# A change to a kernel

A Trainium2 kernel in Tile for eight cores. Each change is traced through the code before it is run; then its result is given, and at the end why.

## The inputs

From the reference program:

~~~python
D_MODEL = 2048
BATCH = 1
SEQ = 1024
DEPTH = 1
CTX_LEN = 256
GRID_W = 64
MIX_WIDTH = D_MODEL
POOL_WIDTH = MIX_WIDTH // 2
SSM_WIDTH = MIX_WIDTH - POOL_WIDTH
POOL_WINDOWS = (2, 4, 8, 16)
POOL_GROUPS = len(POOL_WINDOWS)
POOL_GROUP_W = POOL_WIDTH // POOL_GROUPS
SSM_GROUP_CH = 16
SSM_GROUPS = SSM_WIDTH // SSM_GROUP_CH
SSM_STATE = 64
DT_MIN = 1e-3
DT_MAX = 1e-1
EPS = 1e-6
kernel_name = "hybrid_pool_s5_prefix_dit_block"
_drawn_inputs = setup_float32
def setup_float32(seed: int = 0) -> dict:
    key = jax.random.key(0)
    k = jax.random.split(key, 24)
    nrm = jax.random.normal
    D, G, N, H = D_MODEL, SSM_GROUPS, SSM_STATE, SSM_GROUP_CH
    n_idx = jnp.arange(N, dtype=jnp.float32)
    return {
        "x": nrm(k[0], (BATCH, SEQ, D), jnp.float32),
        "c": nrm(k[1], (BATCH, D), jnp.float32),
        "ctx": nrm(k[2], (BATCH, CTX_LEN, D), jnp.float32),
        "c_ctx": nrm(k[3], (D,), jnp.float32),
        "ada_w": nrm(k[4], (DEPTH, D, 3 * D), jnp.float32) * (0.5 * D ** -0.5),
        "ada_b": 0.01 * nrm(k[5], (DEPTH, 3 * D), jnp.float32),
        "norm_g": 1.0 + 0.01 * nrm(k[6], (DEPTH, D), jnp.float32),
        "in_w": nrm(k[7], (DEPTH, D, 2 * MIX_WIDTH), jnp.float32) * D ** -0.5,
        "pool_w": nrm(k[8], (DEPTH, POOL_GROUPS, POOL_GROUP_W, POOL_GROUP_W), jnp.float32) * POOL_GROUP_W ** -0.5,
        "pool_scale": 1.0 + 0.1 * nrm(k[9], (DEPTH, POOL_WIDTH), jnp.float32),
        "s5_lam_re": -0.5 + 0.01 * nrm(k[10], (DEPTH, 2, G, N), jnp.float32),
        "s5_lam_im": jnp.pi * n_idx + 0.01 * nrm(k[11], (DEPTH, 2, G, N), jnp.float32),
        "s5_log_dt": jax.random.uniform(k[12], (DEPTH, 2, G), jnp.float32,
                                        minval=math.log(DT_MIN), maxval=math.log(DT_MAX)),
        "s5_b_re": nrm(k[13], (DEPTH, 2, G, N, H), jnp.float32) * (2 * H) ** -0.5,
        "s5_b_im": nrm(k[14], (DEPTH, 2, G, N, H), jnp.float32) * (2 * H) ** -0.5,
        "s5_c_re": nrm(k[15], (DEPTH, 2, G, H, N), jnp.float32) * N ** -0.5,
        "s5_c_im": nrm(k[16], (DEPTH, 2, G, H, N), jnp.float32) * N ** -0.5,
        "s5_d": nrm(k[17], (DEPTH, SSM_WIDTH), jnp.float32),
        "glu_w": nrm(k[18], (DEPTH, SSM_WIDTH, 2 * SSM_WIDTH), jnp.float32) * SSM_WIDTH ** -0.5,
        "glu_b": 0.01 * nrm(k[19], (DEPTH, 2 * SSM_WIDTH), jnp.float32),
        "out_w": nrm(k[20], (DEPTH, MIX_WIDTH, D), jnp.float32) * MIX_WIDTH ** -0.5,
        "final_g": 1.0 + 0.01 * nrm(k[21], (D,), jnp.float32),
    }
def setup_float32(seed=0):
    import zlib
    import numpy as np
    out = dict(_drawn_inputs(seed))
    spreads = {}
    factors = {'ctx': 64.0,
     'c_ctx': 64.0,
     'ada_b': 8.0,
     'norm_g': 31.402,
     'pool_scale': 4.068,
     's5_lam_re': 64.0,
     's5_lam_im': 54.392,
     's5_log_dt': 64.0,
     's5_b_re': 64.0,
     's5_b_im': 64.0,
     's5_c_re': 64.0,
     's5_c_im': 64.0,
     'glu_b': 64.0,
     'final_g': 29.898}
    for name, (base, spread) in spreads.items():
        noise = np.random.default_rng([zlib.crc32(name.encode()), seed]).standard_normal(out[name].shape)
        drawn = base * np.exp(spread * noise) if base else spread * noise
        out[name] = __import__('jax').numpy.asarray(drawn.astype(out[name].dtype))
    for name, factor in factors.items():
        out[name] = (out[name] * factor).astype(out[name].dtype)
    return out
def setup_inputs():
    return {k: jnp.asarray(v).astype(jnp.bfloat16) for k, v in setup_float32(0).items()}
~~~

## The kernel

This version passes the check below. Parts that the changes do not touch are left out, as marked.

~~~python
import math
import ml_dtypes
import numpy as np
import concourse.bass as bass
import concourse.tile as tile
from concourse import mybir
from concourse.replica_groups import get_dma_mask_from_physical, logical_to_physical_core_id, CoreAddress
BF = mybir.dt.bfloat16
F32 = mybir.dt.float32
ACT = mybir.ActivationFunctionType
OP = mybir.AluOpType
GROUPS = [list(range(8))]
EPS = 1e-6
MAGIC = 12582912.0
TWO_PI = 6.2831845
def input_shard_spec():
    A = ("core_a", "core_b", "hbm")
    return {
        "x": (None, A, None),
        "ctx": (None, A, None),
        "c": (None, A),
        "c_ctx": (A,),
        "ada_w": (None, A, None),
        "s5_lam_re": (None, None, A, None),
        "s5_lam_im": (None, None, A, None),
        "s5_log_dt": (None, None, A),
        "s5_b_re": (None, None, A, None, None),
        "s5_b_im": (None, None, A, None, None),
        "s5_c_re": (None, None, A, None, None),
        "s5_c_im": (None, None, A, None, None),
        "s5_d": (None, A),
        "out_w": (None, None, A),
    }
def _route(arm, r):
    peer = logical_to_physical_core_id(arm.logical - arm.logical % 8 + r, 0)
    a = CoreAddress.from_physical(peer)
    return a.pnc, a.rid, get_dma_mask_from_physical(arm.pa.phys, peer)
def _engines(arm, r):
    src = logical_to_physical_core_id(arm.logical - arm.logical % 8 + r, 0)
    return bin(get_dma_mask_from_physical(src, arm.pa.phys)).count("1")
def _per_core():
    band = np.zeros((8, 128, 3, 128), np.float32)
# ... lines 43 to 45 left out
        def near(a):
            return (a[None, :] - h <= a[:, None]) & (a[:, None] < a[None, :] + h)
        def cnt(a, n):
            return (np.clip(a + h, 0, n) - np.clip(a - h, 0, n))[None, :]
# ... lines 50 to 53 left out
SHARE = {
    "adaS": "A0", "adaG": "A0", "bpa0": "A0", "adaH": "A1", "bpa1": "A1",
    "w_ps": "W0", "bsaP0": "W0", "w_zz": "W1", "bsaP1": "W1",
    "xa0": "X0", "xa1": "X1", "xa2": "X2", "xa3": "X3",
    "ca": "CA", "ow": "CA", "cn": "CN", "gw": "CN",
    "rt": "R0", "w1": "R0", "v": "R0", "rtu": "R1", "w2": "R1", "m0": "M0", "Vt": "M0", "m1": "M1", "hs": "M1",
    "Qx": "QX", "Qcr": "QC0", "y_sb": "YS", "zt0": "XN", "zt1": "XN", "mA": "QC0", "Qci": "QC1", "zA": "QC1", "DD": "DD", "bp": "DD", "hct": "QT",
    "u_sb": "US", "zs0": "US", "ucT": "UC", "zs1": "UC", "QT": "QT", "xres": "QT", "xr": "XR", "fin": "XR",
    "yT0": "xt0", "yT1": "xt1", "sgm": "xt2", "yg": "xt3", "junk": "J", "m0p": "J", "cr": "CR", "m1p": "XN", "pw": "CR", "xn": "XN", "upc": "A1",
}
ENG = mybir.EngineType
def kernel(tc, ins, outs):
    with tc.manual_schedule(engines={ENG.PE, ENG.Pool, ENG.SP, ENG.DVE, ENG.Activation}):
        _body(tc, ins, outs)
def _body(tc, ins, outs):
    nc = tc.nc
    V, S, G, PE, SY = nc.vector, nc.scalar, nc.gpsimd, nc.tensor, nc.sync
# ... lines 71 to 74 left out
    table = np.concatenate([eq, ep, np.ones((128, 1)), np.full((128, 1), 8.0)], 1).astype(np.float32)
    table_d = nc.inline_tensor(table, "table_c")
    iota_d = nc.inline_tensor(np.tile(np.arange(160), (128, 1)).astype(np.float32), "iota_c")
    ident_d = nc.inline_tensor(np.eye(128).astype(ml_dtypes.bfloat16), "ident_c")
    band_d = nc.inline_tensor(_per_core().astype(ml_dtypes.bfloat16), "band_c")
    with tc.sbuf_pool(name="sb", bufs=1) as sb, tc.psum_pool(name="ps", bufs=8) as pp:
        def T(shape, dt, name, tag=None):
            return sb.tile(shape, dt, name=name, tag=tag or SHARE.get(name, name))
        def edge(inst, dep, kind):
            tc.add_manual_dep(inst.ins, dep.ins.name, mybir.DependencyInfo(kind, mybir.DependencyReason.DATA), reason="issue order")
            return inst
        def after(inst, dep):
            return edge(inst, dep, mybir.DependencyClass.Sync)
        def bank(name, dt=F32):
            return pp.tile([128, 512 if dt == F32 else 1024], dt, name=name, tag="bank")
        xr = T([128, 2048], BF, "xr")
        cr = T([32, 2048], BF, "cr")
        cv = T([128, 2, 2], BF, "cv")
        etab = T([128, 18], F32, "etab")
        iota = T([128, 160], F32, "iota")
        shifts = T([128, 384], BF, "shifts")
        ident = shifts[:, 128:256]
        rowsA = T([40, 128], BF, "rowsA")
        rowsB = T([48, 128], BF, "rowsB")
        ldt = T([8, 2], BF, "ldt")
        adaS = T([128, 2, 2048], BF, "adaS")
        adaH = T([128, 2, 2048], BF, "adaH")
        w_ps = T([128, 16, 2, 128], BF, "w_ps")
        w_zz = T([128, 2, 16, 128], BF, "w_zz")
        w_z = [w_zz[:, z] for z in range(2)]
        Br = T([128, 8, 16], BF, "Br")
        Bi = T([128, 8, 16], BF, "Bi")
        crow = T([128, 2, 128], BF, "crow")
        drow = T([128, 128], BF, "drow")
        ones = T([128, 128], BF, "ones")
        one = T([128, 1], F32, "one")
        hpi = T([128, 1], F32, "hpi")
        warm = T([128, 1], F32, "warm")
        Qxt = T([128, 2, 8, 15, 16], BF, "Qx")
        Qx = [Qxt[:, 0], Qxt[:, 1]]
        xaf = [T([128, 4128], BF, f"xa{j}") for j in range(4)]
        xa = [t[:, 0:4096].rearrange("p (r f) -> p r f", r=8) for t in xaf]
        aw = ins["ada_w"][0].rearrange("(k p) c -> p k c", p=128)
        iw = ins["in_w"][0].rearrange("(k p) c -> p k c", p=128)
        S.dma_start(out=cv[:, :, 0], in_=ins["c"][0].rearrange("(k p) -> p k", p=128))
        S.dma_start(out=cv[:, :, 1], in_=ins["c_ctx"][:].rearrange("(k p) -> p k", p=128))
        SY.dma_start(out=xr[:], in_=ins["x"][0])
        G.memset(one[:], 1.0)
        G.memset(rowsA[:], 0.0)
        G.memset(shifts[:, 0:128], 0.0)
        G.memset(shifts[:, 256:384], 0.0)
        SY.dma_start(out=ident, in_=ident_d[:])
        SY.dma_start(out=rowsA[0:8, :].rearrange("g (d n) -> g d n", d=2), in_=ins["s5_lam_re"][0].rearrange("d g n -> g d n"))
        SY.dma_start(out=rowsA[8:16, :].rearrange("g (d n) -> g d n", d=2), in_=ins["s5_lam_im"][0].rearrange("d g n -> g d n"))
        SY.dma_start(out=ldt[:], in_=ins["s5_log_dt"][0].rearrange("d g -> g d"))
        SY.dma_start(out=adaS[:], in_=aw[:, :, 2048:4096])
        SY.dma_start(out=etab[:], in_=table_d[:])
        SY.dma_start(out=adaH[:], in_=aw[:, :, 0:2048])
        SY.dma_start(out=rowsB[0:16, :], in_=ins["norm_g"][0].rearrange("(j p) -> j p", p=128))
        SY.dma_start(out=rowsB[16:48, :], in_=ins["ada_b"][0, 0:4096].rearrange("(j p) -> j p", p=128))
        pid = SY.partition_id()
        G.memset(ones[:], 1.0)
        for t in xaf:
            G.memset(t[:, 4096:4128], 0.0)
        S.activation(out=warm[:], in_=one[:], func=ACT.Sqrt)
        V.memset(hpi[:], math.pi / 2)
        def square_sum(src, n, name):
            junk = T([128, 2048], BF, "junk")
            ss = T([128, 1], F32, name + "_ss")
            S.activation(out=junk[0:n, :], in_=src, func=ACT.Square, accum_out=ss[0:n, :])
            return ss
        def inv_rms(ss, n, name):
            rin = T([128, 1], F32, name + "_rin")
            V.tensor_scalar(out=rin[0:n, :], in0=ss[0:n, :], scalar1=1.0 / 2048, scalar2=EPS, op0=OP.mult, op1=OP.add)
            S.sqrt(out=rin[0:n, :], in_=rin[0:n, :])
            V.reciprocal(out=rin[0:n, :], in_=rin[0:n, :])
            return rin
        V.tensor_copy(out=rowsA[32:40, :].rearrange("g (d n) -> g d n", d=2), in_=ldt[:].unsqueeze(2).broadcast_to([8, 2, 64]))
        b = bank("colp", BF)
        PE.transpose(b[:, 0:40], rowsA[:], ident[0:40, 0:40])
        cols = T([128, 40], F32, "cols")
        V.tensor_copy(out=cols[:], in_=b[:, 0:40])
        xn = T([128, 2048], BF, "xn")
        cn = T([32, 2048], BF, "cn")
        rin = inv_rms(square_sum(xr[:], 128, "rx"), 128, "rx")
        th = T([128, 4], F32, "th")
        cvf = cv[:].rearrange("p a b -> p (a b)")
        S.activation(out=th[:], in_=cvf, func=ACT.Tanh, scale=0.5)
        lre, lim, ldc = cols[:, 0:8], cols[:, 8:16], cols[:, 32:40]
        dt = T([128, 8], F32, "dt")
        S.activation(out=dt[:], in_=ldc, func=ACT.Exp)
        for h in range(4):
            V.tensor_scalar(out=xn[:, 512 * h:512 * h + 512], in0=xr[:, 512 * h:512 * h + 512], scalar1=rin[:], scalar2=None, op0=OP.mult)
        xt = [T([128, 16, 4, 8], BF, f"xt{j}") for j in range(4)]
        ct = T([128, 16, 32], BF, "ct")
        ca = T([128, 8, 16, 32], BF, "ca")
        xtp = []
        for j in range(4):
            b = bank(f"xtp{j}", BF)
            for q in range(4):
                PE.transpose(b[:, 128 * q:128 * q + 128], xn[:, 128 * (4 * j + q):128 * (4 * j + q) + 128], ident)
            xtp.append(b)
        def xt_copy(e, j):
            return e(out=xt[j][:].rearrange("p c k e -> p k c e"), in_=xtp[j][:, 0:512].rearrange("p (k c e) -> p k c e", k=4, c=16))
        xt_copy(S.copy, 0)
        V.tensor_scalar(out=th[:], in0=th[:], scalar1=1.0, scalar2=0.5, op0=OP.add, op1=OP.mult)
        sc = T([128, 2, 2], BF, "sc")
        V.tensor_tensor(out=sc[:].rearrange("p a b -> p (a b)"), in0=th[:], in1=cvf, op=OP.mult)
        ar = T([128, 8], F32, "ar")
        rho = T([128, 8], F32, "rho")
        V.tensor_tensor(out=ar[:], in0=lre, in1=dt[:], op=OP.mult)
        V.tensor_tensor(out=rho[:], in0=lim, in1=dt[:], op=OP.mult)
# ... lines 187 to 189 left out
        tmp8 = T([128, 8], F32, "tmp8")
        eb = etab[:].unsqueeze(1).broadcast_to([128, 8, 18])
        V.tensor_tensor(out=mag[:], in0=ar[:].unsqueeze(2).broadcast_to([128, 8, 18]), in1=eb, op=OP.mult)
        V.tensor_scalar(out=rho[:], in0=rho[:], scalar1=1.0 / (2.0 * math.pi), scalar2=None, op0=OP.mult)
        def frac(eng, out, in_, tmp):
            eng.tensor_scalar(out=tmp, in0=in_, scalar1=MAGIC, scalar2=MAGIC, op0=OP.add, op1=OP.subtract)
            eng.tensor_tensor(out=out, in0=in_, in1=tmp, op=OP.subtract)
        S.activation(out=mag[:], in_=mag[:], func=ACT.Exp)
        frac(V, rho[:], rho[:], tmp8[:])
        V.tensor_tensor(out=ang[:], in0=rho[:].unsqueeze(2).broadcast_to([128, 8, 18]), in1=eb, op=OP.mult)
        frac(V, ang[:], ang[:], tmpa[:])
        absa = T([128, 8, 18], F32, "absa")
        V.scalar_tensor_tensor(out=absa[:], in0=ang[:], scalar=0.25, in1=ang[:], op0=OP.is_gt, op1=OP.subtract)
        shp = T([128, 64], F32, "shp")
        def ada(src, i):
            b = bank(f"ada{i}")
            first = None
            for j in range(16):
                for k in range(2):
                    m = PE.matmul(b[:, 2 * j:2 * j + 2], src[:, k, 128 * j:128 * j + 128], sc[:, k], start=k == 0, stop=k == 1)
                    first = first or m
            return b, first
        def load_ps(j, dep):
            ks = slice(4 * j, 4 * j + 4)
            for w in range(2):
                d = SY.dma_start(out=w_ps[:, ks, w], in_=iw[:, ks, bass.ds(pid * 128 + 1024 * w, 128)])
                if w == 0 and dep is not None:
                    after(d, dep)
        bS, _ = ada(adaS, 0)
        bH, mH = ada(adaH, 1)
        load_ps(0, mH)
        load_ps(1, None)
        SY.dma_start(out=cr[:], in_=ins["ctx"][0])
        V.tensor_copy(out=shp[:, 0:32], in_=bS[:, 0:32])
        sg = T([128, 8, 64], F32, "sg")
        Are = T([128, 8, 18], F32, "Are")
        Aim = T([128, 8, 18], F32, "Aim")
        S.activation(out=Aim[:], in_=ang[:], func=ACT.Sin, scale=TWO_PI)
        S.activation(out=Are[:], in_=absa[:], func=ACT.Sin, scale=-TWO_PI, bias=hpi[:])
        S.copy(out=shp[:, 32:64], in_=bH[:, 0:32])
        S.activation(out=warm[:], in_=one[:], func=ACT.Sqrt)
        V.tensor_tensor(out=Are[:], in0=Are[:], in1=mag[:], op=OP.mult)
        V.tensor_tensor(out=Aim[:], in0=Aim[:], in1=mag[:], op=OP.mult)
        den = T([128, 8], F32, "den")
        t0 = T([128, 8], F32, "t0")
        t1 = T([128, 8], F32, "t1")
        t2 = T([128, 8], F32, "t2")
        fr = T([128, 8], F32, "fr")
        fi = T([128, 8], F32, "fi")
        V.tensor_tensor(out=den[:], in0=lre, in1=lre, op=OP.mult)
        V.tensor_tensor(out=t0[:], in0=lim, in1=lim, op=OP.mult)
        V.tensor_tensor(out=den[:], in0=den[:], in1=t0[:], op=OP.add)
        V.reciprocal(out=den[:], in_=den[:])
        V.tensor_scalar(out=t0[:], in0=Are[:, :, 16], scalar1=-1.0, scalar2=None, op0=OP.add)
        V.tensor_tensor(out=t1[:], in0=t0[:], in1=lre, op=OP.mult)
        V.tensor_tensor(out=t2[:], in0=Aim[:, :, 16], in1=lim, op=OP.mult)
        V.tensor_tensor(out=t1[:], in0=t1[:], in1=t2[:], op=OP.add)
        V.tensor_tensor(out=fr[:], in0=t1[:], in1=den[:], op=OP.mult)
        V.tensor_tensor(out=t1[:], in0=Aim[:, :, 16], in1=lre, op=OP.mult)
        V.tensor_tensor(out=t2[:], in0=t0[:], in1=lim, op=OP.mult)
        V.tensor_tensor(out=t1[:], in0=t1[:], in1=t2[:], op=OP.subtract)
        V.tensor_tensor(out=fi[:], in0=t1[:], in1=den[:], op=OP.mult)
# ... lines 252 to 255 left out
        b = bank("colb", BF)
        PE.transpose(b[:, 0:48], rowsB[:], ident[0:48, 0:48])
        colb = T([128, 48], F32, "colb")
        V.tensor_copy(out=colb[:], in_=b[:, 0:48])
        b = bank("spin")
        for _ in range(9):
            PE.matmul(b[:], ident, xn[:, 0:512], start=True, stop=True)
        Cr = T([128, 8, 16], BF, "Cr")
        Ci = T([128, 8, 16], BF, "Ci")
        nCi = T([128, 8, 16], BF, "nCi")
        mod = T([128, 2, 16, 2], F32, "mod")
        rt = T([128, 8, 160], F32, "rt")
        rtu = T([128, 8, 160], F32, "rtu")
        CT = T([128, 8, 160], BF, "CT")
        ST = T([128, 8, 160], BF, "ST")
        DD = T([128, 8, 16], BF, "DD")
# ... lines 272 to 280 left out
        def outer(e, ta, tb, out, A0, B0, A1, B1, op):
            def ex(a):
                return a.unsqueeze(3).broadcast_to(s4)
            def bx(x):
                return x.unsqueeze(2).broadcast_to(s4)
            e.tensor_tensor(out=ta, in0=ex(A0), in1=bx(B0), op=OP.mult)
            e.tensor_tensor(out=tb, in0=ex(A1), in1=bx(B1), op=OP.mult)
            yield None
            yield e.tensor_tensor(out=out, in0=ta, in1=tb, op=op)
        def xchg(outs_, ins_, sem, pattern, gather):
            cc_.remote_dma_broadcast_einops(outs_, ins_, remote_sem=sem, **{"repeat" if gather else "rearrange": pattern})
            cc_.wait_inc(sem, 16, acquire=[outs_])
        def xkv(k):
            return xa[k // 4].rearrange("p r (c k e) -> p k (r c) e", k=4, e=8)[:, k % 4]
        def modulate(j, n=4, s=0):
            for k in range(4 * j + s, 4 * j + n):
                V.tensor_scalar(out=xkv(k), in0=xkv(k), scalar1=mod[:, 0, k, 0:1], scalar2=mod[:, 1, k, 0:1], op0=OP.mult, op1=OP.add)
        ups = [bank(f"ups{h}") for h in range(4)]
        def proj(j, n=4, s=0):
            for k in range(4 * j + s, 4 * j + n):
                xv = xkv(k)
                for e in range(8):
                    PE.matmul(ups[e // 2][:, 256 * (e % 2):256 * (e % 2) + 256], xv[:, :, e], w_ps[:, k].rearrange("p a b -> p (a b)"), start=k == 0 and e % 2 == 0, stop=k == 15 and e % 2 == 1)
        def spread(i):
            S.copy(out=Qx[i][0:64, :, 0:8], in_=Qc[i][0:64])
            S.copy(out=Qx[i][64:128, :, 7:15], in_=Qc[i][64:128])
        with tc.collective(replica_groups=GROUPS, shared_outs=[sg[:], ca[:]] + xa, sems=6) as cc_:
            def xgather(j):
                xchg(xa[j], xt[j][:].rearrange("p c k e -> p (c k e)"), cc_.sems[2 + j], "R p f -> S p R f", True)
            xgather(0)
            xchg(sg[:], shp[:], cc_.sems[0], "R p f -> S p R f", True)
            G.memset(Qxt[:].rearrange("p a b c d -> p (a b c d)").bitcast(F32), 0.0)
            for d in range(2):
                G.dma_start(out=Br[64 * d:64 * d + 64], in_=ins["s5_b_re"][0, d].rearrange("g n c -> n g c"))
                G.dma_start(out=Bi[64 * d:64 * d + 64], in_=ins["s5_b_im"][0, d].rearrange("g n c -> n g c"))
            gcol, adab = colb[:, 0:16], colb[:, 16:48]
            V.tensor_reduce(out=mod[:].rearrange("p i a b -> p (i a b)"), in_=sg[:].rearrange("p r f -> p f r"), axis=mybir.AxisListType.X, op=OP.add)
            V.tensor_tensor(out=mod[:, 0], in0=mod[:, 0], in1=adab[:, 16:32].unsqueeze(2).broadcast_to([128, 16, 2]), op=OP.add)
            V.tensor_tensor(out=mod[:, 1], in0=mod[:, 1], in1=adab[:, 0:16].unsqueeze(2).broadcast_to([128, 16, 2]), op=OP.add)
            V.scalar_tensor_tensor(out=mod[:, 0], in0=mod[:, 0], scalar=1.0, in1=gcol.unsqueeze(2).broadcast_to([128, 16, 2]), op0=OP.add, op1=OP.mult)
            def mod_t(j, k):
                a = dict(out=xt[j][:, :, k], in_=xtp[j][:, 128 * k:128 * k + 128].rearrange("p (c e) -> p c e", e=8))
                sv, bv = mod[:, 0, 4 * j + k, 0:1], mod[:, 1, 4 * j + k, 0:1]
                return S.activation(func=ACT.Identity, scale=sv, bias=bv, **a)
            for j in range(1, 4):
                for k in range(4):
                    m = mod_t(j, k)
                    if k == 3 and j < 3:
                        load_ps(j + 1, m)
                        if j == 1:
                            SY.dma_start(out=iota[:], in_=iota_d[:])
                xgather(j)
                if j == 1:
                    for i, nm in enumerate(("s5_c_re", "s5_c_im")):
                        G.dma_start(out=crow[:, i].rearrange("p (d n) -> p d n", d=2), in_=ins[nm][0].rearrange("d g h n -> (g h) d n"))
                    G.dma_start(out=drow[:], in_=ins["s5_d"][0].partition_broadcast(128))
            modulate(0)
            proj(0)
            frb, fib = fr[:].unsqueeze(2).broadcast_to(s3), fi[:].unsqueeze(2).broadcast_to(s3)
            V.tensor_tensor(out=bbr[:], in0=Br[:], in1=frb, op=OP.mult)
            V.tensor_tensor(out=u0[:], in0=Bi[:], in1=fib, op=OP.mult)
            V.tensor_tensor(out=bbr[:], in0=bbr[:], in1=u0[:], op=OP.subtract)
            V.tensor_tensor(out=bbi[:], in0=Bi[:], in1=frb, op=OP.mult)
            V.tensor_tensor(out=u0[:], in0=Br[:], in1=fib, op=OP.mult)
            V.tensor_tensor(out=bbi[:], in0=bbi[:], in1=u0[:], op=OP.add)
            c_ss = square_sum(cr[:], 32, "rc")
            qr = outer(V, m0[:], m1[:], Qc[0][:], eQr, bbr[:], eQi, bbi[:], OP.subtract)
            next(qr)
            cin = T([128, 1], F32, "rc_rin")
            V.tensor_scalar(out=cin[0:32, :], in0=c_ss[0:32, :], scalar1=1.0 / 2048, scalar2=EPS, op0=OP.mult, op1=OP.add)
            S.sqrt(out=cin[0:32, :], in_=cin[0:32, :])
            next(qr)
            V.reciprocal(out=cin[0:32, :], in_=cin[0:32, :])
            V.tensor_scalar(out=cn[:], in0=cr[:], scalar1=cin[0:32, :], scalar2=None, op0=OP.mult)
            proj(1)
            b = bank("ctp", BF)
            for q in range(16):
                PE.transpose(b[:, 32 * q:32 * q + 32], cn[:, 128 * q:128 * q + 128], ident[0:32, 0:32])
            cs = [128, 16, 32]
            hct = T(cs, F32, "hct")
            V.tensor_tensor(out=hct[:], in0=b[:, 0:512].rearrange("p (a b) -> p a b", a=16), in1=mod[:, 0, :, 1:2].broadcast_to(cs), op=OP.mult)
            ctl = V.tensor_tensor(out=ct[:], in0=hct[:], in1=mod[:, 1, :, 1:2].broadcast_to(cs), op=OP.add)
            spread(0)
            qi = outer(G, m0p[:], m1p[:], Qc[1][:], eQr, bbi[:], eQi, bbr[:], OP.add)
            next(qi)
            next(qi)
            xchg(ca[:], ct[:], cc_.sems[1], "R p k t -> S p R k t", True)
            G.tensor_tensor(out=rt[:], in0=ang[:, :, 17:18].broadcast_to([128, 8, 160]), in1=iota[:].unsqueeze(1).broadcast_to([128, 8, 160]), op=OP.mult)
            proj(2, 3)
            b = bank("crowp", BF)
            for i in range(2):
                PE.transpose(b[:, 128 * i:128 * i + 128], crow[:, i], ident)
            V.tensor_copy(out=Cr[:].rearrange("p a b -> p (a b)"), in_=b[:, 0:128])
            V.tensor_copy(out=Ci[:].rearrange("p a b -> p (a b)"), in_=b[:, 128:256])
            V.tensor_scalar(out=nCi[:], in0=Ci[:], scalar1=-1.0, scalar2=None, op0=OP.mult)
            V.tensor_copy(out=R8[:], in_=mag[:, :, 17:18].broadcast_to([128, 8, 160]))
            proj(2, 4, 3)
        G.memset(R8[:, :, 0:1], 0.0)
        G.tensor_tensor(out=DD[:], in0=ident[:, 112:128].unsqueeze(1).broadcast_to([128, 8, 16]), in1=drow[:].rearrange("p (g h) -> p g h", g=8), op=OP.mult)
        for Z in (outer(G, m0p[:], m1p[:], Pm[0][:], ePr, Cr[:], ePi, Ci[:], OP.subtract),
                  outer(G, m0p[:], m1p[:], Pm[1][:], ePr, nCi[:], ePi, Cr[:], OP.subtract)):
# ... lines 382 to 385 left out
        V.scalar_tensor_tensor(out=rtu[:], in0=rt[:], scalar=0.25, in1=rt[:], op0=OP.is_gt, op1=OP.subtract)
        S.activation(out=ST[:], in_=rt[:], func=ACT.Sin, scale=TWO_PI)
        S.activation(out=CT[:], in_=rtu[:], func=ACT.Sin, scale=-TWO_PI, bias=hpi[:])
        QT = T([128, 8, 2, 128], BF, "QT")
        for gh in range(2):
            b = bank(f"qtp{gh}", BF)
            for g4 in range(4):
                for i in range(2):
                    o = (g4 * 2 + i) * 128
                    PE.transpose(b[:, o:o + 128], Qc[i][:, 4 * gh + g4].rearrange("p k c -> p (k c)"), ident)
            V.tensor_copy(out=QT[:, 4 * gh:4 * gh + 4].rearrange("p a b c -> p (a b c)"), in_=b[:])
        hc = ca
        proj(3, 2)
        ucp = bank("ucp")
        for k in range(16):
            PE.matmul(ucp[:, 0:256], w_ps[:, k, 1], hc[:, :, k], start=k == 0, stop=k == 15)
        uc = T([128, 8, 32], BF, "uc")
        S.copy(out=uc[:].rearrange("p e (r c) -> p r c e", r=8), in_=ucp[:, 0:256].rearrange("p (r c e) -> p r c e", r=8, e=8))
        proj(3, 3, 2)
        b = bank("uctp", BF)
        for e in range(8):
            PE.transpose(b[0:32, 128 * e:128 * e + 128], uc[:, e], ident)
        ucT = T([32, 8, 8, 16], BF, "ucT")
        V.tensor_copy(out=ucT[:].rearrange("p g k c -> p k g c"), in_=b[0:32, :].rearrange("p (k g c) -> p k g c", k=8, g=8))
        proj(3, 4, 3)
        U = T([128, 8, 160], BF, "U")
        b2 = bank("uctp2", BF)
        for g in range(8):
            PE.transpose(b2[:, 32 * g:32 * g + 32], ucT[:, g].rearrange("p k c -> p (k c)"), ident[0:32, 0:32])
        lag = bank("lag")
        D = T([128, 2, 128], BF, "D")
        def lags(gs_):
            for g in gs_:
                for part, m in ((0, 128), (1, 112)):
                    o = 128 * part + 16 * g
                    for i in range(2):
                        lw = Qx[i][:, g].rearrange("p e c -> p (e c)")[:, 128 * part:128 * part + m]
                        PE.matmul(lag[0:m, o:o + 16], lw, (Cr, nCi)[i][:, g], start=i == 0, stop=i == 1 and part == 1)
                    if part == 0:
                        PE.matmul(lag[:, o:o + 16], ident, DD[:, g], start=False, stop=True)
# ... lines 426 to 430 left out
        S.copy(out=U[:, :, 0:32], in_=b2[:, 0:256].rearrange("p (g c) -> p g c", g=8))
# ... lines 432 to 441 left out
        V.tensor_copy(out=U[:, 0:4, 32:160], in_=b[:, 0:512].rearrange("p (g c) -> p g c", g=4))
        S.copy(out=U[:, 4:8, 32:160], in_=b[:, 512:1024].rearrange("p (g c) -> p g c", g=4))
# ... lines 444 to 448 left out
        fgb = T([128, 256], BF, "fgb")
        pw = T([128, 4, 2, 256], BF, "pw")
        ow = T([128, 16, 256], BF, "ow")
# ... lines 452 to 455 left out
        SY.dma_start(out=band[:].rearrange("p a b -> p (a b)"), in_=band_d[bass.ds(pid, 1)].squeeze(0))
        SY.dma_start(out=rows2[0:16, :], in_=ins["ada_b"][0, 4096:6144].rearrange("(j p) -> j p", p=128))
        SY.dma_start(out=rows2[16:24, :], in_=ins["pool_scale"][0].rearrange("(j p) -> j p", p=128))
        for y in range(2):
            SY.dma_start(out=rows2[24 + 4 * y:28 + 4 * y, :], in_=ins["glu_b"][0, 1024 * y:1024 * y + 1024].rearrange("(j p) -> j p", p=128)[bass.ds(pid, 1), :].broadcast_to([4, 128]))
        SY.dma_start(out=adaG[:], in_=aw[:, :, 4096:6144])
        for y in range(2):
            SY.dma_start(out=gw[:, :, y], in_=ins["glu_w"][0].rearrange("(k p) c -> p k c", p=128)[:, :, bass.ds(pid * 128 + 1024 * y, 128)])
        SY.dma_start(out=pw[:], in_=ins["pool_w"][0].rearrange("q (i p) c -> p q i c", p=128))
        SY.dma_start(out=ow[:], in_=ins["out_w"][0].rearrange("(k p) c -> p k c", p=128))
        SY.dma_start(out=fgb[:], in_=ins["final_g"][bass.ds(pid * 256, 256)].partition_broadcast(128))
        Vt = T([128, 2, 8, 160], BF, "Vt")
        R8v = R8[:].rearrange("p a b -> p (a b)")
        def summaries(gh):
            for g in range(4 * gh, 4 * gh + 4):
                b = bank(f"vps{g}")
                for i in range(2):
                    o = 160 * i
                    PE.matmul(b[0:64, o:o + 160], QT[:, g, i, 0:64], U[:, g, :], start=True, stop=True)
                    PE.matmul(b[64:128, o:o + 32], QT[:, g, i, 64:128], U[:, g, 31::-1], start=True, stop=True)
                    PE.matmul(b[64:128, o + 32:o + 160], QT[:, g, i, 64:128], U[:, g, 159:31:-1], start=True, stop=True)
                (V.tensor_copy if g in (1, 3) else S.copy)(out=Vt[:, :, g, :], in_=b[:, 0:320].rearrange("p (i c) -> p i c", i=2))
# ... lines 478 to 481 left out
        def half4(gh):
            return slice(4 * gh, 4 * gh + 4)
        def rotate(src, gh, e, parts):
            q = half4(gh)
            for p in parts:
                if p == 0:
                    e.tensor_tensor(out=w1[:, :, q], in0=src[:, :, q], in1=CT[:, q].unsqueeze(1).broadcast_to([128, 2, 4, 160]), op=OP.mult)
                else:
                    e.tensor_tensor(out=w2[:, p - 1, q], in0=src[:, 2 - p, q], in1=ST[:, q], op=OP.mult)
        def pre_add(gh):
            q = half4(gh)
            V.tensor_tensor(out=w1[:, 0, q], in0=w1[:, 0, q], in1=w2[:, 0, q], op=OP.add)
            V.tensor_tensor(out=w1[:, 1, q], in0=w1[:, 1, q], in1=w2[:, 1, q], op=OP.subtract)
        def scan(gh):
            q = half4(gh)
            for i in range(2):
                V.tensor_tensor_scan(out=gs[:, i, q].rearrange("p a b -> p (a b)"), data0=R8v[:, 640 * gh:640 * gh + 640],
                                     data1=w1[:, i, q].rearrange("p a b -> p (a b)"), initial=0.0, op0=OP.mult, op1=OP.add)
        def states(gh):
            q = half4(gh)
            for i, op in ((0, OP.subtract), (1, OP.add)):
                V.tensor_tensor(out=hs[0:64, i, q], in0=w1[0:64, i, q, 31:159], in1=w2[0:64, i, q, 31:159], op=op)
                V.tensor_tensor(out=hs[64:128, i, q], in0=w1[64:128, i, q, 158:30:-1], in1=w2[64:128, i, q, 158:30:-1], op=op)
        y_sb = T([128, 8, 8, 16], BF, "y_sb")
        def readout(gh):
            b = bank(f"yps{gh}")
            n = 0
            for g4 in range(4):
                g = 4 * gh + g4
                o = b[:, 128 * g4:128 * g4 + 128]
                for lw, rw in ((U[:, g, 32:160], TT[:, :, g]), (hs[:, 0, g], Pm[0][:, g].rearrange("p k c -> p (k c)")), (hs[:, 1, g], Pm[1][:, g].rearrange("p k c -> p (k c)"))):
                    PE.matmul(o, lw, rw, start=n == 0, stop=n == 11)
                    n += 1
            S.activation(out=y_sb[:, :, 4 * gh:4 * gh + 4, :].rearrange("p k g h -> p g k h"),
                         in_=b[:].rearrange("p (g k h) -> p g k h", g=4, k=8), func=ACT.Gelu_apprx_tanh)
        zs = [T([128, 1024], BF, f"zs{z}") for z in range(2)]
        def z_part(z, ks=range(16), acc=None):
            acc = acc or [bank(f"zp{z}{h}") for h in range(2)]
            for k in ks:
                for h in range(2):
                    PE.matmul(acc[h][:], w_z[z][:, k], xkv(k)[:, 64 * h:64 * h + 64], start=k == 0, stop=k == 15)
            return acc
        def z_silu(z, acc):
            zt = T([128, 2, 512], F32, f"zt{z}")
            for h in range(2):
                S.activation(out=zt[:, h], in_=acc[h][:], func=ACT.Tanh, scale=0.5)
                V.scalar_tensor_tensor(out=zs[z][:, 512 * h:512 * h + 512], in0=zt[:, h], scalar=1.0, in1=acc[h][:], op0=OP.add, op1=OP.mult)
# ... lines 529 to 541 left out
        S.copy(out=D[:, 0], in_=lag[:, 0:128])
        S.copy(out=D[0:112, 1], in_=lag[0:112, 128:256])
# ... lines 544 to 551 left out
        TT = T([128, 8, 8, 16], BF, "TT")
# ... lines 553 to 564 left out
        S.copy(out=rsT, in_=b[:])
# ... lines 566 to 579 left out
        S.copy(out=gp[:], in_=b[:, 0:16])
# ... lines 581 to 583 left out
        S.copy(out=cols2[:], in_=b[:, 0:32])
        hb = T([128, 1], F32, "hb")
        S.mul(out=hb[:], in_=cols2[:, 28:29], mul=0.5)
        S.activation(out=warm[:], in_=one[:], func=ACT.Gelu_apprx_tanh)
        gg = T([128, 8, 16], F32, "gg")
        xres = T([128, 8, 256], BF, "xres")
# ... lines 590 to 593 left out
        with tc.collective(replica_groups=GROUPS, shared_outs=[zA[:], xres[:], gg[:], mA[:]] + [t[:] for t in ya + bpa], sems=8) as cc_:
# ... lines 595 to 599 left out
            del z0p
            xchg(zA[:], zs[0][:].rearrange("p (s t) -> p s t", s=8), cc_.sems[0], "R p S t -> S p R t", False)
            readout(1)
            readout(0)
# ... lines 604 to 606 left out
            for e in range(8):
                PE.transpose(b[:, 128 * e:128 * e + 128], y_sb[:, e].rearrange("p g h -> p (g h)"), ident)
            for h in range(2):
                (V.tensor_copy if h else S.copy)(out=yT[h][:].rearrange("p (c e) -> p e c", e=8), in_=b[:].rearrange("p (e c) -> p e c", e=8)[:, :, 64 * h:64 * h + 64])
            for h in range(2):
                xchg(ya[h][:], yT[h][:], cc_.sems[4 + h], "R p f -> S p R f", True)
            bp = T([128, 8, 128], BF, "bp")
            pbk = [bank(f"pbk{h}") for h in range(2)]
# ... lines 615 to 621 left out
            for h in range(2):
                xchg(bpa[h][:], bp[:, 4 * h:4 * h + 4], cc_.sems[6 + h], "R p k t -> S p R k t", True)
        gcl = T([128, 16], F32, "gcl")
        V.tensor_reduce(out=gcl[:], in_=gg[:].rearrange("p r f -> p f r"), axis=mybir.AxisListType.X, op=OP.add)
        V.tensor_tensor(out=gcl[:], in0=gcl[:], in1=cols2[:, 0:16], op=OP.add)
        vpid = nc.s_assert_within(V.partition_id(), min_val=0, max_val=7)
        gdg = T([128, 2, 128], BF, "gdg")
        for i in range(2):
            V.tensor_scalar(out=gdg[:, i], in0=ident, scalar1=gcl[:, bass.ds(2 * vpid + i, 1)], scalar2=None, op0=OP.mult)
        z_part(1, range(3, 16), z1p)
        z_silu(1, z1p)
        del z1p
        b = bank("gbc")
        PE.matmul(b[:, 0:256], ones[:], gdg[:].rearrange("p a b -> p (a b)"), start=True, stop=True)
        gbc = T([128, 2, 256], BF, "gbc_sb")
        V.tensor_scalar(out=gbc[:, 0], in0=b[:, 0:256], scalar1=0.5, scalar2=None, op0=OP.mult)
        V.tensor_scalar(out=gbc[:, 1], in0=b[:, 0:256], scalar1=0.25, scalar2=None, op0=OP.mult)
        for h in range(2):
            V.tensor_tensor(out=ow[:, 8 * h:8 * h + 8], in0=ow[:, 8 * h:8 * h + 8], in1=gbc[:, h:h + 1].broadcast_to([128, 8, 256]), op=OP.mult)
        recv = [t[:].rearrange("p (i r f) -> p i r f", i=2, r=8) for t in xaf]
        fin = T([128, 8, 258], BF, "fin")
        v = T([128, 4, 256], F32, "v")
        vj = T([128, 256], BF, "vj")
        sst = T([128, 8], F32, "sst")
        eps = T([128, 1], F32, "eps")
        V.memset(eps[:], EPS)
        ops = {}
        def out_mm(r, ks):
            if r not in ops:
                ops[r] = bank(f"ops{r}")
            b = ops[r]
            for k in ks:
                lw = bpa[k // 4][:, r, k % 4] if k < 8 else bsa[r // 2][:, k - 8, 128 * (r % 2):128 * (r % 2) + 128]
                PE.matmul(b[:, 0:256], lw, ow[:, k], start=k == 0, stop=k == 15)
        def out_block(r):
            b = ops.pop(r)
            vr = v[:, r % 4]
            V.tensor_tensor(out=vr, in0=b[:, 0:256], in1=xres[:, r], op=OP.add)
            S.activation(out=vj[:], in_=vr, func=ACT.Square, accum_out=sst[:, r:r + 1])
            S.copy(out=fin[:, r, 256:257], in_=sst[:, r:r + 1])
            S.activation(out=fin[:, r, 257:258], in_=fin[:, r, 256:257], func=ACT.Identity, scale=-1.0, bias=sst[:, r:r + 1])
            G.tensor_tensor(out=fin[:, r, 0:256], in0=vr, in1=fgb[:], op=OP.mult)
        def send(r):
            rv = recv[r // 2][:, r % 2]
            for arm in tc.SwitchCoreId([mybir.EngineType.Pool], n=128):
                pnc, rid, mask = _route(arm, 0)
                cc_.remote_dma(rv[:, arm.logical % 8], fin[:, r], remote_sem=cc_.sems[r], pid=pnc, routing_id=rid, dma_engine_mask=mask)
                if arm.logical % 8 == 0:
                    cc_.wait_inc(cc_.sems[r], sum(_engines(arm, c) for c in range(8)), acquire=[rv])
        rs = T([128, 8], F32, "rs")
        def finish(r):
            rv = recv[r // 2][:, r % 2]
            o = rs[:, r:r + 1]
            V.tensor_reduce(out=o, in_=rv[:, :, 256:258], axis=mybir.AxisListType.XY, op=OP.add)
            S.activation(out=o, in_=o, func=ACT.Sqrt, scale=1.0 / 2048, bias=eps[:])
        def scale(r):
            rv = recv[r // 2][:, r % 2]
            V.reciprocal(out=rs[:, r:r + 1], in_=rs[:, r:r + 1])
            n = 2 if r == 7 else 1
            for h in range(n):
                c = slice(8 // n * h, 8 // n * (h + 1))
                V.tensor_scalar(out=rv[:, c, 0:256], in0=rv[:, c, 0:256], scalar1=rs[:, r:r + 1], scalar2=None, op0=OP.mult)
                for arm in tc.SwitchCoreId([ENG.SP], n=128):
                    if arm.logical % 8 == 0:
                        SY.dma_start(out=outs[0][0, 128 * r:128 * r + 128].rearrange("t (q f) -> t q f", q=8)[:, c], in_=rv[:, c, 0:256])
        bs = [T([128, 256], BF, f"bs{q}") for q in range(4)]
        bsaP = [T([128, 2, 8, 256], BF, f"bsaP{i}") for i in range(2)]
        bsa = [bsaP[q // 2][:, q % 2] for q in range(4)]
        for rv in recv:
            G.memset(rv[:, :, :, 256:258], 1.0)
        with tc.collective(replica_groups=GROUPS, shared_outs=bsa + recv, sems=12) as cc_:
            for h in range(2):
                gb = [bank(f"glu{h}{y}") for y in range(2)]
# ... lines 695 to 698 left out
                yg = T([128, 512], BF, "yg")
                S.activation(out=sgm[:], in_=gb[1][:], func=ACT.Tanh, scale=0.5, bias=hb[:])
                V.scalar_tensor_tensor(out=yg[:], in0=gb[0][:], scalar=cols2[:, 24:25], in1=zs[1][:, 512 * h:512 * h + 512], op0=OP.add, op1=OP.mult)
                for q in range(2):
                    V.scalar_tensor_tensor(out=bs[2 * h + q][:], in0=sgm[:, 256 * q:256 * q + 256], scalar=1.0, in1=yg[:, 256 * q:256 * q + 256], op0=OP.add, op1=OP.mult)
                    xchg(bsa[2 * h + q], bs[2 * h + q][:], cc_.sems[8 + 2 * h + q], "R p f -> S p R f", True)
            S.activation(out=warm[:], in_=one[:], func=ACT.Sqrt)
            for r in range(8):
                if 2 < r < 7:
                    finish(r - 2)
                if r == 0:
                    out_mm(0, range(8))
                    out_mm(1, range(8))
                out_mm(r, range(8 if r < 2 else 0, 16))
                out_block(r)
                send(r)
                if 2 < r:
                    scale(r - 2)
                if r == 6:
                    finish(5)
                for e in {2: [0], 7: [6, 7]}.get(r, []):
                    finish(e)
                    scale(e)
~~~

## The check

Each version is built for the chip and then run in the instruction-level simulator with its race detector on. The run must end, and the outputs must be finite and agree with the reference within bounds. A version can fail by a data race, a semaphore race, a deadlock, NaN or inf, wrong values, a read of memory that it has not written, or a refusal by the build. The simulator fills memory that was never written with NaN and refuses most reads of bytes that still belong to an earlier tile. Tile gives a tile its slot at its first write; tiles of one tag take their slots in the order in which the code first writes them, while other ready work may be reordered; a deadlock over slots is found when the kernel is built.

## Change 1, to the kernel above

~~~diff
--- before.py
+++ after.py
@@ -11,6 +11,7 @@
 OP = mybir.AluOpType
 GROUPS = [list(range(8))]
 EPS = 1e-6
+RMS = 2048.0 ** -0.5
 MAGIC = 12582912.0
 TWO_PI = 6.2831845
 def input_shard_spec():
@@ -109,6 +110,7 @@
         ones = T([128, 128], BF, "ones")
         one = T([128, 1], F32, "one")
         hpi = T([128, 1], F32, "hpi")
+        eps = T([128, 1], F32, "eps")
         warm = T([128, 1], F32, "warm")
         Qxt = T([128, 2, 8, 15, 16], BF, "Qx")
         Qx = [Qxt[:, 0], Qxt[:, 1]]
@@ -119,34 +121,34 @@
         S.dma_start(out=cv[:, :, 0], in_=ins["c"][0].rearrange("(k p) -> p k", p=128))
         S.dma_start(out=cv[:, :, 1], in_=ins["c_ctx"][:].rearrange("(k p) -> p k", p=128))
         SY.dma_start(out=xr[:], in_=ins["x"][0])
+        G.memset(rowsA[:], 0.0)
         G.memset(one[:], 1.0)
-        G.memset(rowsA[:], 0.0)
-        G.memset(shifts[:, 0:128], 0.0)
-        G.memset(shifts[:, 256:384], 0.0)
         SY.dma_start(out=ident, in_=ident_d[:])
-        SY.dma_start(out=rowsA[0:8, :].rearrange("g (d n) -> g d n", d=2), in_=ins["s5_lam_re"][0].rearrange("d g n -> g d n"))
-        SY.dma_start(out=rowsA[8:16, :].rearrange("g (d n) -> g d n", d=2), in_=ins["s5_lam_im"][0].rearrange("d g n -> g d n"))
-        SY.dma_start(out=ldt[:], in_=ins["s5_log_dt"][0].rearrange("d g -> g d"))
         SY.dma_start(out=adaS[:], in_=aw[:, :, 2048:4096])
-        SY.dma_start(out=etab[:], in_=table_d[:])
+        S.dma_start(out=rowsA[0:8, :].rearrange("g (d n) -> g d n", d=2), in_=ins["s5_lam_re"][0].rearrange("d g n -> g d n"))
+        S.dma_start(out=rowsA[8:16, :].rearrange("g (d n) -> g d n", d=2), in_=ins["s5_lam_im"][0].rearrange("d g n -> g d n"))
+        G.dma_start(out=ldt[:], in_=ins["s5_log_dt"][0].rearrange("d g -> g d"))
+        G.dma_start(out=etab[:], in_=table_d[:])
         SY.dma_start(out=adaH[:], in_=aw[:, :, 0:2048])
         SY.dma_start(out=rowsB[0:16, :], in_=ins["norm_g"][0].rearrange("(j p) -> j p", p=128))
         SY.dma_start(out=rowsB[16:48, :], in_=ins["ada_b"][0, 0:4096].rearrange("(j p) -> j p", p=128))
+        G.memset(shifts[:, 0:128], 0.0)
+        G.memset(shifts[:, 256:384], 0.0)
         pid = SY.partition_id()
         G.memset(ones[:], 1.0)
         for t in xaf:
             G.memset(t[:, 4096:4128], 0.0)
         S.activation(out=warm[:], in_=one[:], func=ACT.Sqrt)
         V.memset(hpi[:], math.pi / 2)
+        V.memset(eps[:], EPS)
         def square_sum(src, n, name):
             junk = T([128, 2048], BF, "junk")
             ss = T([128, 1], F32, name + "_ss")
-            S.activation(out=junk[0:n, :], in_=src, func=ACT.Square, accum_out=ss[0:n, :])
+            S.activation(out=junk[0:n, :], in_=src, func=ACT.Square, scale=RMS, accum_out=ss[0:n, :])
             return ss
         def inv_rms(ss, n, name):
             rin = T([128, 1], F32, name + "_rin")
-            V.tensor_scalar(out=rin[0:n, :], in0=ss[0:n, :], scalar1=1.0 / 2048, scalar2=EPS, op0=OP.mult, op1=OP.add)
-            S.sqrt(out=rin[0:n, :], in_=rin[0:n, :])
+            S.activation(out=rin[0:n, :], in_=ss[0:n, :], func=ACT.Sqrt, bias=eps[0:n, :])
             V.reciprocal(out=rin[0:n, :], in_=rin[0:n, :])
             return rin
         V.tensor_copy(out=rowsA[32:40, :].rearrange("g (d n) -> g d n", d=2), in_=ldt[:].unsqueeze(2).broadcast_to([8, 2, 64]))
@@ -219,7 +221,6 @@
         bH, mH = ada(adaH, 1)
         load_ps(0, mH)
         load_ps(1, None)
-        SY.dma_start(out=cr[:], in_=ins["ctx"][0])
         V.tensor_copy(out=shp[:, 0:32], in_=bS[:, 0:32])
         sg = T([128, 8, 64], F32, "sg")
         Are = T([128, 8, 18], F32, "Are")
@@ -227,6 +228,7 @@
         S.activation(out=Aim[:], in_=ang[:], func=ACT.Sin, scale=TWO_PI)
         S.activation(out=Are[:], in_=absa[:], func=ACT.Sin, scale=-TWO_PI, bias=hpi[:])
         S.copy(out=shp[:, 32:64], in_=bH[:, 0:32])
+        xt_copy(S.copy, 1)
         S.activation(out=warm[:], in_=one[:], func=ACT.Sqrt)
         V.tensor_tensor(out=Are[:], in0=Are[:], in1=mag[:], op=OP.mult)
         V.tensor_tensor(out=Aim[:], in0=Aim[:], in1=mag[:], op=OP.mult)
@@ -309,6 +311,7 @@
                 xchg(xa[j], xt[j][:].rearrange("p c k e -> p (c k e)"), cc_.sems[2 + j], "R p f -> S p R f", True)
             xgather(0)
             xchg(sg[:], shp[:], cc_.sems[0], "R p f -> S p R f", True)
+            xgather(1)
             G.memset(Qxt[:].rearrange("p a b c d -> p (a b c d)").bitcast(F32), 0.0)
             for d in range(2):
                 G.dma_start(out=Br[64 * d:64 * d + 64], in_=ins["s5_b_re"][0, d].rearrange("g n c -> n g c"))
@@ -317,20 +320,21 @@
             V.tensor_reduce(out=mod[:].rearrange("p i a b -> p (i a b)"), in_=sg[:].rearrange("p r f -> p f r"), axis=mybir.AxisListType.X, op=OP.add)
             V.tensor_tensor(out=mod[:, 0], in0=mod[:, 0], in1=adab[:, 16:32].unsqueeze(2).broadcast_to([128, 16, 2]), op=OP.add)
             V.tensor_tensor(out=mod[:, 1], in0=mod[:, 1], in1=adab[:, 0:16].unsqueeze(2).broadcast_to([128, 16, 2]), op=OP.add)
-            V.scalar_tensor_tensor(out=mod[:, 0], in0=mod[:, 0], scalar=1.0, in1=gcol.unsqueeze(2).broadcast_to([128, 16, 2]), op0=OP.add, op1=OP.mult)
+            mlast = V.scalar_tensor_tensor(out=mod[:, 0], in0=mod[:, 0], scalar=1.0, in1=gcol.unsqueeze(2).broadcast_to([128, 16, 2]), op0=OP.add, op1=OP.mult)
             def mod_t(j, k):
                 a = dict(out=xt[j][:, :, k], in_=xtp[j][:, 128 * k:128 * k + 128].rearrange("p (c e) -> p c e", e=8))
                 sv, bv = mod[:, 0, 4 * j + k, 0:1], mod[:, 1, 4 * j + k, 0:1]
                 return S.activation(func=ACT.Identity, scale=sv, bias=bv, **a)
-            for j in range(1, 4):
+            load_ps(2, mlast)
+            SY.dma_start(out=cr[:], in_=ins["ctx"][0])
+            SY.dma_start(out=iota[:], in_=iota_d[:])
+            for j in range(2, 4):
                 for k in range(4):
                     m = mod_t(j, k)
-                    if k == 3 and j < 3:
-                        load_ps(j + 1, m)
-                        if j == 1:
-                            SY.dma_start(out=iota[:], in_=iota_d[:])
+                if j == 2:
+                    load_ps(3, m)
                 xgather(j)
-                if j == 1:
+                if j == 2:
                     for i, nm in enumerate(("s5_c_re", "s5_c_im")):
                         G.dma_start(out=crow[:, i].rearrange("p (d n) -> p d n", d=2), in_=ins[nm][0].rearrange("d g h n -> (g h) d n"))
                     G.dma_start(out=drow[:], in_=ins["s5_d"][0].partition_broadcast(128))
@@ -343,16 +347,17 @@
             V.tensor_tensor(out=bbi[:], in0=Bi[:], in1=frb, op=OP.mult)
             V.tensor_tensor(out=u0[:], in0=Br[:], in1=fib, op=OP.mult)
             V.tensor_tensor(out=bbi[:], in0=bbi[:], in1=u0[:], op=OP.add)
+            modulate(1, 2)
+            for k in (6, 7):
+                S.activation(out=xkv(k), in_=xkv(k), func=ACT.Identity, scale=mod[:, 0, k, 0:1], bias=mod[:, 1, k, 0:1])
             c_ss = square_sum(cr[:], 32, "rc")
             qr = outer(V, m0[:], m1[:], Qc[0][:], eQr, bbr[:], eQi, bbi[:], OP.subtract)
             next(qr)
-            cin = T([128, 1], F32, "rc_rin")
-            V.tensor_scalar(out=cin[0:32, :], in0=c_ss[0:32, :], scalar1=1.0 / 2048, scalar2=EPS, op0=OP.mult, op1=OP.add)
-            S.sqrt(out=cin[0:32, :], in_=cin[0:32, :])
             next(qr)
-            V.reciprocal(out=cin[0:32, :], in_=cin[0:32, :])
+            cin = inv_rms(c_ss, 32, "rc")
             V.tensor_scalar(out=cn[:], in0=cr[:], scalar1=cin[0:32, :], scalar2=None, op0=OP.mult)
             proj(1)
+            proj(2, 1)
             b = bank("ctp", BF)
             for q in range(16):
                 PE.transpose(b[:, 32 * q:32 * q + 32], cn[:, 128 * q:128 * q + 128], ident[0:32, 0:32])
@@ -366,7 +371,7 @@
             next(qi)
             xchg(ca[:], ct[:], cc_.sems[1], "R p k t -> S p R k t", True)
             G.tensor_tensor(out=rt[:], in0=ang[:, :, 17:18].broadcast_to([128, 8, 160]), in1=iota[:].unsqueeze(1).broadcast_to([128, 8, 160]), op=OP.mult)
-            proj(2, 3)
+            proj(2, 3, 1)
             b = bank("crowp", BF)
             for i in range(2):
                 PE.transpose(b[:, 128 * i:128 * i + 128], crow[:, i], ident)
@@ -642,25 +647,29 @@
         fin = T([128, 8, 258], BF, "fin")
         v = T([128, 4, 256], F32, "v")
         vj = T([128, 256], BF, "vj")
-        sst = T([128, 8], F32, "sst")
-        eps = T([128, 1], F32, "eps")
-        V.memset(eps[:], EPS)
+        finf = fin[:].rearrange("p r f -> p (r f)").bitcast(F32)
+        recf = [t[:].bitcast(F32).rearrange("p (i r f) -> p i r f", i=2, r=8) for t in xaf]
         ops = {}
         def out_mm(r, ks):
-            if r not in ops:
+            new = r not in ops
+            if new:
                 ops[r] = bank(f"ops{r}")
             b = ops[r]
+            if r == 7:
+                PE.matmul(b[:, 0:256], ident, xres[:, r], start=True, stop=False)
+                new = False
             for k in ks:
                 lw = bpa[k // 4][:, r, k % 4] if k < 8 else bsa[r // 2][:, k - 8, 128 * (r % 2):128 * (r % 2) + 128]
-                PE.matmul(b[:, 0:256], lw, ow[:, k], start=k == 0, stop=k == 15)
+                PE.matmul(b[:, 0:256], lw, ow[:, k], start=new and k == 0, stop=k == 15)
         def out_block(r):
             b = ops.pop(r)
-            vr = v[:, r % 4]
-            V.tensor_tensor(out=vr, in0=b[:, 0:256], in1=xres[:, r], op=OP.add)
-            S.activation(out=vj[:], in_=vr, func=ACT.Square, accum_out=sst[:, r:r + 1])
-            S.copy(out=fin[:, r, 256:257], in_=sst[:, r:r + 1])
-            S.activation(out=fin[:, r, 257:258], in_=fin[:, r, 256:257], func=ACT.Identity, scale=-1.0, bias=sst[:, r:r + 1])
-            G.tensor_tensor(out=fin[:, r, 0:256], in0=vr, in1=fgb[:], op=OP.mult)
+            if r == 7:
+                vr = b[:, 0:256]
+            else:
+                vr = v[:, r % 4]
+                V.tensor_tensor(out=vr, in0=b[:, 0:256], in1=xres[:, r], op=OP.add)
+            S.activation(out=vj[:], in_=vr, func=ACT.Square, scale=RMS, accum_out=finf[:, 129 * r + 128:129 * r + 129])
+            (V if r == 7 else G).tensor_tensor(out=fin[:, r, 0:256], in0=vr, in1=fgb[:], op=OP.mult)
         def send(r):
             rv = recv[r // 2][:, r % 2]
             for arm in tc.SwitchCoreId([mybir.EngineType.Pool], n=128):
@@ -672,8 +681,8 @@
         def finish(r):
             rv = recv[r // 2][:, r % 2]
             o = rs[:, r:r + 1]
-            V.tensor_reduce(out=o, in_=rv[:, :, 256:258], axis=mybir.AxisListType.XY, op=OP.add)
-            S.activation(out=o, in_=o, func=ACT.Sqrt, scale=1.0 / 2048, bias=eps[:])
+            V.tensor_reduce(out=o, in_=recf[r // 2][:, r % 2, :, 128], axis=mybir.AxisListType.X, op=OP.add)
+            S.activation(out=o, in_=o, func=ACT.Sqrt, bias=eps[:])
         def scale(r):
             rv = recv[r // 2][:, r % 2]
             V.reciprocal(out=rs[:, r:r + 1], in_=rs[:, r:r + 1])
~~~

### Trace

1. Hunks in order.
   - Constant `RMS = 2048.0 ** -0.5`.
   - Tile `eps` [128,1] F32 moves to the top, own tag.
   - Prologue: `G.memset(rowsA[:], 0.0)` goes first. The two `rowsA` loads move to the Activation queue. `ldt` and `etab` move to the Pool queue. The `shifts` memsets move later.
   - `square_sum` gets `scale=RMS`; `inv_rms` becomes one Sqrt with `bias=eps[0:n, :]`.
   - The `cr` load moves; `xt_copy(S.copy, 1)` is added (tile `xt1`, bank `xtp1`).
   - `xgather(1)` moves directly after the `sg` exchange (`sems[3]`).
   - `load_ps(2, mlast)`, `cr` and `iota` loads; the `mod_t` loop is now j = 2, 3.
   - `modulate(1, 2)` plus two ScalarE modulations; `cin` comes from `inv_rms`; `proj(2, 1)` and `proj(2, 3, 1)`.
   - Tail: `finf`, `recf`, a residual matmul for r = 7, no `sst`, and an F32 `finish`.

2. Prologue loads. `S.dma_start(out=rowsA[0:8, :]...)` overwrites bytes that `G.memset(rowsA[:], 0.0)` writes. Can it land before the memset? The memset precedes it in code and both name the same tile, so Tile's access history makes the Activation queue wait. Rows 16:32 keep zeros, and rows 32:40 are filled by the copy from `ldt`, so the 40-row transpose reads only written bytes. The `shifts` memsets cover columns 0:128 and 256:384; `ident` is 128:256, so moving them past the ident load changes no value. `ldt` (BF to BF) and `etab` (F32 table to F32) need no cast and are plain copies, which the Pool queue may issue.

3. RMS arithmetic. Square(RMS·x) is x²/2048, so the accumulator holds the mean square. The next line is `S.activation(out=rin[0:n, :], in_=ss[0:n, :], func=ACT.Sqrt, bias=eps[0:n, :])`, i.e. sqrt(mean + EPS), and the reciprocal follows. The old form multiplied by 1/2048 and added EPS, the same quantity. The writer of `eps` is `V.memset(eps[:], EPS)`, placed before the first `inv_rms` call. For n = 32 the output, input and bias all start at partition 0. Nothing printed reads `rx_ss` or `rc_ss` as an unscaled sum.

4. Block j = 1. Formerly `mod_t(1, k)` sent modulated data; now the raw copy goes out. Is every chunk 4..7 modulated exactly once? `modulate(1, 2)` runs `range(4, 6)`, giving 4 and 5; the added loop does 6 and 7 with `scale=mod[:, 0, k, 0:1]` and `bias=mod[:, 1, k, 0:1]`. The remaining loop `range(2, 4)` touches chunks 8..15 only, at the sender. Every chunk is therefore done once: 0..3 by `modulate(0)`, 4..7 here, 8..15 in `mod_t`.

5. Layout of the raw copy. `xt_copy` writes `xt[1]` viewed as p k c e from 512 columns split (k c e). `mod_t` wrote `xt[j][:, :, k]` from columns 128k split (c e). Element (c,k,e) comes from column 128k+8c+e either way. `xkv` then splits 512 as (c k e) with 32 elements per c, 16·32 = 512, so (r c) merges to 128 rows at step 32. That matches the sender.

6. Does the modulation read `xa[1]` before it arrives? `xgather(1)` calls `xchg`, which ends in `cc_.wait_inc(sem, 16, acquire=[outs_])` on `xa[1]`, in code ahead of both modulating groups. `proj(1)` follows them in code, and its reads of 4..7 depend on the VectorE and ScalarE writes. Semaphore numbers stay distinct: 0 for `sg`, 1 for `ca`, 2..5 for blocks 0..3, each awaited once.

7. Could the new order lock engines? PE: `proj(1)` needs ScalarE on chunks 6, 7, which need `xa[1]`; `proj(2, 1)` needs `xa[2]`. Pool runs xgather(0), sg, xgather(1), xgather(2), xgather(3). ScalarE before chunk 6: the copy of `xtp1`, then `mod_t(2,*)` and `mod_t(3,*)`, needing `mod` and the transposes. VectorE makes `mod` from `sg` and `colb`, before anything that waits on later gathers. `cn`, whose transposes now follow `proj(2, 1)`, needs `cr`, loaded by SP after `load_ps(2, mlast)`. SP then stops at `load_ps(3, m)` until `mod_t(2, 3)`. All edges point backward in code; no cycle forms, and every core sends each block before awaiting it.

8. The projection ranges: `proj(2, 1)` is k = 8, `proj(2, 3, 1)` is 9 and 10, `proj(2, 4, 3)` is 11. Start remains only at k = 0 and stop only at k = 15. `w_ps` chunks: load_ps(0) and (1) early, (2) after `mlast`, (3) after `m`; all sixteen are loaded before use in code order. `mlast` is the return of a VectorE instruction, used through `dep.ins.name` as `mH` and `m` are.

9. PSUM slots. `xtp1` is now released earlier, by the copy. Before `ups0..3` the first writes are colp, xtp0..3, ada0, ada1, colb, spin: nine, so one reuses a released slot (colp after the `cols` copy). `ups0..3` reuse released xtp0, xtp1, ada or colb slots, each with its readers earlier in code. Tag CR still sees `cr` then `pw`; tag J still sees the two junks before the first `m0p` write at `qi`.

10. F32 view of `fin`. Flat length is 8·258 = 2064 BF, or 1032 F32. Column 129r+128 is BF elements 258r+256 and 258r+257: r = 0 gives 256, 257; r = 3 gives F32 515, BF 1030, 1031 = 774+256, 774+257; r = 7 gives F32 1031, the last. Row pitch is 516 bytes, a multiple of 4, so F32 alignment holds. The accumulator write and the 0:256 write cover all 258 elements before `send` reads `fin[:, r]`.

11. F32 view of the receive buffers. 4128 BF is 2064 F32 = 2·8·129, and index 128 is BF 256:258 of each source slice. `finish` reduces [128,8] over X into [128,1]. The sum over eight sources of (partial squares)/2048 is the mean, then sqrt with `eps`; the dropped 1/2048 is already in. On non-receiving cores the field holds two BF ones, bits 0x3F803F80, about 1.002 as F32, so finite. The read uses the same tile bytes that `acquire=[rv]` covers, which orders it after arrival. The high/low BF pair is gone, so precision improves.

12. `out_mm` by hand. r = 0: first call new, start at k = 0; second call k = 8..15, no start. r = 1 likewise. r = 4: one call, start at k = 0, stop at 15. r = 7: one call, `PE.matmul(b[:, 0:256], ident, xres[:, r], start=True, stop=False)`, then `new = False`, so k = 0 accumulates. The Trainium skill's PSUM page says a first matmul with the clearing flag resets the written bits and overwrites, and later ones add; the residual is kept and counted once. `ident`ᵀ·xres is xres, both BF with 128 contraction rows.

13. `out_block(7)`. `vr` is PSUM. Square on ScalarE may read it; the product is moved to VectorE, with one PSUM input and `fgb` in SBUF, output BF in SBUF. Pool, which cannot reach PSUM, is avoided for r = 7. Can the two reads collide in the bank? The PSUM page says even read against read collides, but Tile's bank tracker serializes two engines on one bank of a tensor. The r = 7 product is a separate instruction from `send`, which waits on both writers of `fin[:, 7]`.

14. Space and removals. `sst` (32 bytes per partition) goes away, `eps` merely moves; no large growth. Removed fin copies carried no wait beyond their own bytes. `_per_core` is partly left out but untouched.

15. Weighing. No step leads to a failure. The riskiest new access is the F32 accumulator in `fin` and its read as `recf[r // 2][:, r % 2, :, 128]`; steps 10 and 11 close it through the 129-word pitch and `acquire=[rv]`. Next is the r = 7 bank shared by two readers, closed by step 13. The forecast is a pass.

Verdict before the run: it passes the check (chance of passing: 86 in 100).

### Result

The version produced NaN or inf.

~~~text
concourse.bass_interp.WorkerFailure: Worker process crashed during simulation: 1 (exit code 1), 2 (exit code 1), 3 (exit code 1), 5 (exit code 1), 6 (exit code 1), 7 (exit code 1)
Worker 1 raised bass_rust.NonfiniteError: fin_1152 has 3 nan elements, 0.009084302325581396%
(The other workers' errors are in this exception's `raised`, and on stderr.)
~~~

## Trying a fix

Worker 1's message, the only one printed in full, names `fin_1152` with 3 nan elements, 0.009084302325581396%. That is 3 of 33024 = 128 x 258, the size of one `fin[:, r]` seen as BF. The change makes Square put its F32 sum at `finf[:, 129 * r + 128:129 * r + 129]`, over BF elements 256 and 257 of that row. `send` still reads `fin[:, r]` as BF. Element 256 is then the low mantissa half of the sum, nearly arbitrary bits; about 1 in 128 such halves has an all-ones exponent and a nonzero fraction, a BF NaN. Some of 128 rows are therefore expected to show one. Step 10 checked addresses, not these values. The send has to carry the row under a type that makes every word finite. F32 views at both ends do so without restoring the removed pair of copies.

~~~diff
--- before.py
+++ after.py
@@ -672,10 +672,10 @@
             (V if r == 7 else G).tensor_tensor(out=fin[:, r, 0:256], in0=vr, in1=fgb[:], op=OP.mult)
         def send(r):
-            rv = recv[r // 2][:, r % 2]
+            rf = recf[r // 2][:, r % 2]
             for arm in tc.SwitchCoreId([mybir.EngineType.Pool], n=128):
                 pnc, rid, mask = _route(arm, 0)
-                cc_.remote_dma(rv[:, arm.logical % 8], fin[:, r], remote_sem=cc_.sems[r], pid=pnc, routing_id=rid, dma_engine_mask=mask)
+                cc_.remote_dma(rf[:, arm.logical % 8], finf[:, 129 * r:129 * r + 129], remote_sem=cc_.sems[r], pid=pnc, routing_id=rid, dma_engine_mask=mask)
                 if arm.logical % 8 == 0:
-                    cc_.wait_inc(cc_.sems[r], sum(_engines(arm, c) for c in range(8)), acquire=[rv])
+                    cc_.wait_inc(cc_.sems[r], sum(_engines(arm, c) for c in range(8)), acquire=[rf])
         rs = T([128, 8], F32, "rs")
         def finish(r):
@@ -699,5 +699,5 @@
         for rv in recv:
             G.memset(rv[:, :, :, 256:258], 1.0)
-        with tc.collective(replica_groups=GROUPS, shared_outs=bsa + recv, sems=12) as cc_:
+        with tc.collective(replica_groups=GROUPS, shared_outs=bsa + recf, sems=12) as cc_:
             for h in range(2):
                 gb = [bank(f"glu{h}{y}") for y in range(2)]
~~~

Each of the 129 words sent is finite: word 128 is the sum, and each other word takes its exponent from a finite BF product in its upper half. Both sides still span 516 bytes per partition, so layout, counts and space are unchanged; `scale` reads only BF 0:256. The risks are how the remote copy and shared buffers take bitcast views, and a fault in the tail that the early stop hid. A pass is likely. Chance of passing: 84 in 100.

The patched version passed the check.

The pass confirms that the BF view in the send was what stopped the run; the patched version was not run on a chip. The patch quiets the check: the bytes sent, their places and the counts are unchanged, and nothing of the change is given up. The edits to `acquire=` and `shared_outs=` were not tested alone. The cause's "about 1 in 128" is false: for arbitrary bits it is about 1 in 258, or 0.5 per block, so a given block need not show one.

## Why change 1 failed

The rule, from the message and the passing repair together, is that a non-finite element of an operand that a `remote_dma` reads, in the operand's own dtype, stops the run. Before the change columns 256 and 257 held genuine bf16 numbers, a rounded sum and its remainder. Only the simulator's check objects to the BF form, since this copy, BF at both ends, casts nothing.

The trace in hindsight. Step 10 is true as far as it goes: the writes do cover "all 258 elements before `send` reads `fin[:, r]`". It never asked in which dtype `send` reads them.

Step 11 tried only the harmless direction: two BF ones read as F32, about 1.002. The opposite reading, an F32 word as two BF values, stood in the unchanged `send` line. Step 14 passed over the removed `S.copy` into column 256 and the ACTIVATE into column 257 by looking only for waits. Those lines were what kept the columns valid bf16.

Step 15 is false in "No step leads to a failure" and in its forecast. It named this very accumulator as the riskiest access but closed it on pitch and `acquire=[rv]`, which settle place and order, not dtype. The declaration `fin = T([128, 8, 258], BF, "fin")` beside the F32 bitcast showed the mixture before the run. The patched version sends and receives through the F32 views.

To carry over. When a change stores F32 words in a BF tile through a bitcast view, check every remaining reader of those bytes, unchanged DMA sends included, for its dtype: a low half read as bf16 can be a NaN or an infinity to the simulator even where the bytes are only copied.
